# A change to a kernel

A Trainium2 kernel in raw Bass. Each change is traced through the code before it is run; then its result is given, and at the end why.

## The inputs

From the reference program:

~~~python
D_MODEL = 1024
BATCH = 1
SEQ = 512
DEPTH = 1
N_META = 16
SSM_WIDTH = 1024
SSM_GROUP = 16
SSM_GROUPS = SSM_WIDTH // SSM_GROUP
SSM_STATE = 64
DT_MIN = 1e-3
DT_MAX = 1e-1
HGRN_WIDTH = 1024
HGRN_HEAD_DIM = 128
HGRN_HEADS = HGRN_WIDTH // HGRN_HEAD_DIM
HGRN_CHUNK = 16
D_FF = 2816
CONV_WIDTH = 3
EPS = 1e-6
IN_COLS = SSM_WIDTH + 4 * HGRN_WIDTH + 2 * D_MODEL
GRID_W = 64
N_MEM = 256
HEAD_DIM = 64
NA_HEADS = 6
NA_WIDTH = NA_HEADS * HEAD_DIM
NA_WIN_ROWS = 8
NA_WIN_COLS = 16
RW_HEADS = 6
RW_WIDTH = RW_HEADS * HEAD_DIM
DECAY_LORA = 64
AAA_LORA = 64
GATE_LORA = 128
MEM_HEADS = 4
MEM_WIDTH = MEM_HEADS * HEAD_DIM
N_BRANCH = 3
N_EXPERTS = 16
EC_CAPACITY = 2
EXPERT_FF = 2 * D_MODEL
RMS_EPS = 1e-6
GN_EPS = 64e-5
IN_WIDTHS = (NA_WIDTH, NA_WIDTH, NA_WIDTH, RW_WIDTH, RW_WIDTH, RW_WIDTH, DECAY_LORA, AAA_LORA, GATE_LORA, MEM_WIDTH, D_MODEL, D_MODEL, D_MODEL)
D_IN = sum(IN_WIDTHS)
_drawn_inputs = setup_inputs
def setup_inputs(seed=0):
    out = dict(first_inputs(seed))
    for name, value in second_inputs(seed + 1).items():
        if name != "x":
            out[name + "_2"] = value
    return out
def setup_inputs(seed=0):
    import zlib
    import numpy as np
    out = dict(_drawn_inputs(seed))
    spreads = {}
    factors = {'ssm_lambda_re': 64.0,
     'ssm_b_re': 3.042,
     'ssm_b_im': 3.367,
     'ssm_c_re': 3.165,
     'ssm_c_im': 3.294,
     'hgrn_norm_g': 4.797,
     'ffn_norm_g': 2.764,
     'conv_b': 4.631,
     'norm_mix_g_2': 3.333,
     'norm_mem_g_2': 8.0,
     'na_rpb_2': 32.689,
     'rw_mu_w_2': 25.702,
     'rw_w2_2': 2.913,
     'rw_a0_2': 3.421,
     'rw_k_k_2': 55.52,
     'rw_k_a_2': 5.349,
     'rw_ln_g_2': 44.136,
     'rw_ln_b_2': 58.128,
     'norm_ffn_g_2': 11.905,
     'norm_final_g_2': 7.766}
    for name, (base, spread) in spreads.items():
        noise = np.random.default_rng([zlib.crc32(name.encode()), seed]).standard_normal(out[name].shape)
        drawn = base * np.exp(spread * noise) if base else spread * noise
        out[name] = jnp.asarray(drawn.astype(out[name].dtype))
    for name, factor in factors.items():
        out[name] = (out[name] * factor).astype(out[name].dtype)
    return out
~~~

## The kernel

This version passes the check below. Parts that the changes do not touch are left out, as marked.

~~~python
from contextlib import ExitStack
import itertools
import numpy as np
import concourse.bass as bass
from concourse import mybir
P = 128
ALU = mybir.AluOpType
ACT = mybir.ActivationFunctionType
F32 = mybir.dt.float32
X = mybir.AxisListType.X
D_MODEL = 1024
KT = D_MODEL // P
SEQ = 512
N_META = 16
LEN = SEQ + N_META
# ... lines 16 to 19 left out
def opener(nc, ctx, stage):
    free = sorted(nc.free_semaphores)
    half = len(free) // 2
# ... lines 23 to 30 left out
    def sb(name, shape, dt=F32):
        return ctx.enter_context(nc.sbuf_tensor(f"{stage}_{name}", shape, dt))
    def ps(name, shape):
        return ctx.enter_context(nc.psum_tensor(f"{stage}_{name}", shape, F32))
# ... lines 35 to 40 left out
    nc.tensor.matmul(to, w_high, x_low, start=start, stop=False)
    nc.tensor.matmul(to, w_low, x_high, start=False, stop=False)
    return nc.tensor.matmul(to, w_high, x_high, start=False, stop=stop)
def project_chain(nc, stage, steps, out_dram, x_first, w, w_high, w_low, res, e, x_raw, x_high, x_low, gain, gain_dram, sq_sum, w_next, w_next_high, w_next_low,
# ... lines 45 to 55 left out
    with ExitStack() as ctx:
# ... lines 57 to 81 left out
        w_ready = sem("w_ready")
# ... lines 83 to 87 left out
        stored = sem("stored")
# ... lines 89 to 103 left out
        with nc.Block() as block:
# ... lines 105 to 166 left out
            def _(act):
# ... lines 168 to 181 left out
                for g, (n, j) in enumerate(slots):
                    s = g % 2
                    _, _, epilogue, _, goes_to = steps[n]
                    if g + 1 < len(slots):
                        split_w_high(g + 1)
                    if j == 1 and n + 1 < len(steps) and steps[n + 1][0] is not None:
# ... lines 188 to 204 left out
                    if goes_to == "out":
                        act.dma_start(out_dram.rearrange("(m p) t -> p m t", p=P)[:, tiles(j)],
                                      res[:, tiles(j)]).then_inc(stored, 16)
# ... lines 208 to 225 left out
                act.wait_ge(stored, 16 * per_step)
            @block.vector
            def _(dve):
                def split_w_low(g):
# ... lines 230 to 233 left out
                    nc.vector.tensor_tensor(w_low[:, g % 2, 0:kt], w[:, g % 2, 0:kt], w_high[:, g % 2, 0:kt].bitcast(F32),
                                            ALU.subtract).then_inc(w_ready, 1)
                def split_x_low(n, k):
                    dve.wait_ge(x_high_ready, x_before[n] + k + 1)
                    nc.vector.tensor_tensor(x_lows[n % 2][:, k], (x_raw if n >= 1 else x_first)[:, k], x_highs[n % 2][:, k].bitcast(F32),
                                            ALU.subtract).then_inc(x_ready, 1)
# ... lines 240 to 243 left out
                for g, (n, j) in enumerate(slots):
                    s = g % 2
                    _, _, epilogue, _, goes_to = steps[n]
# ... lines 247 to 249 left out
                    if j == 1 and n + 1 < len(steps) and steps[n + 1][0] is not None:
# ... lines 251 to 256 left out
                    if n >= 1 and steps[n - 1][4] == "x":
# ... lines 258 to 262 left out
                    elif epilogue == "gate_add":
                        nc.vector.tensor_tensor(flat(gate[:, s]), y_of(s), flat(gate[:, s]), ALU.mult).then_inc(gated, 1)
                        dve.wait_ge(gated, sum(steps[i][2] == "gate_add" for i, _ in slots[:g + 1]))
# ... lines 266 to 269 left out
                    if goes_to == "x":
                        dve.wait_ge(x_high_ready, x_before[n + 1] + nm * (j + 1))
                        nc.vector.tensor_tensor(x_lows[(n + 1) % 2][:, tiles(j)], to,
                                                x_highs[(n + 1) % 2][:, tiles(j)].bitcast(F32),
                                                ALU.subtract).then_inc(x_ready, nm)
                    if goes_to == "out":
                        for k in range(nm * j, nm * j + nm):
                            dve.wait_ge(next_high_ready, k + 1)
                            nc.vector.scalar_tensor_tensor(x_low[:, k], res[:, k], gain[:, k:k + 1], x_high[:, k].bitcast(F32),
                                                           ALU.mult, ALU.subtract).then_inc(next_ready, 1)
# ... lines 280 to 288 left out
                        if j in (1, 2):
                            dve.wait_ge(w_next_high_ready, j)
                            nc.vector.tensor_tensor(w_next_low[:, j - 1], w_next[:, j - 1], w_next_high[:, j - 1].bitcast(F32),
                                                    ALU.subtract).then_inc(w_next_ready, 1)
def conv_gated_ffn(nc, stage, x_dram, x_high, x_low, sq_sum, w, w_high, w_low, w_up_dram, conv_w_dram, conv_b_dram, w_down_dram,
# ... lines 294 to 303 left out
    with ExitStack() as ctx:
# ... lines 305 to 316 left out
        w_ready = sem("w_ready")
# ... lines 318 to 329 left out
        out_ready = sem("out_ready")
# ... lines 331 to 345 left out
        with nc.Block() as block:
            @block.sync
            def _(sp):
                sp.dma_start(gains[:], gains_dram).then_inc(gains_loaded, 16)
                for n in range(4, items + 2):
                    s = n % 2
                    if n < items:
                        sp.wait_ge(w_ready, n - 3)
# ... lines 354 to 361 left out
                    if n >= FT + 3 and (n - FT - 3) % 2 == 0:
# ... lines 363 to 365 left out
                        else:
                            sp.wait_ge(out_ready, m - 1)
                        sp.dma_start(res_of(m), x_dram[m * P:(m + 1) * P, first:]).then_inc(res_loaded[m % 2], 16)
                sp.wait_ge(w_ready, items - 3)
# ... lines 370 to 372 left out
            def _(pe):
                for t in range(1, FT):
                    s = t % 2
                    if t >= 2:
                        pe.wait_ge(w_ready, t - 1)
                        pe.wait_ge(y_ready, t - 1)
                    for g in range(2):
                        for h in range(halves):
                            for k in range(kt):
                                tokens = slice(h * hw, (h + 1) * hw)
                                done = three_passes(nc, prod[:, s, g, h, 0:hw], w_high[:, s, g, k], w_low[:, s, g, k],
                                                    x_high[:, k, tokens], x_low[:, k, tokens], k == 0, k == kt - 1)
                    done.then_inc(prod_ready, 1)
                for n in range(FT, items):
                    m, half = divmod(n - FT, 2)
                    pe.wait_ge(w_ready, n - 1)
                    if half == 0:
                        if m < 2:
                            pe.wait_ge(y_ready, FT - 1 + m)
                        else:
                            pe.wait_ge(out_ready, m - 1)
                    high, low = piece_of(w_high, n % 2), piece_of(w_low, n % 2)
# ... lines 395 to 403 left out
            def _(act):
# ... lines 405 to 435 left out
                for m in range(kt):
                    if m < kt - 1:
                        split_w_high(FT + 2 * m + 2)
                    if m >= 1:
                        act.wait_ge(out_ready, m)
# ... lines 441 to 449 left out
            def _(dve):
                nc.vector.memset(y[:], 0.0).then_inc(consts_ready, 1)
                dve.wait_ge(consts_ready, 1)
                def split_w_low(n):
# ... lines 454 to 457 left out
                    if n < FT:
                        nc.vector.tensor_tensor(w_low[:, s], w[:, s], w_high[:, s].bitcast(F32), ALU.subtract).then_inc(w_ready, 1)
                    else:
                        nc.vector.tensor_tensor(piece_of(w_low, s), piece_of(w, s), piece_of(w_high, s).bitcast(F32),
                                                ALU.subtract).then_inc(w_ready, 1)
                def split_hidden_low(t):
                    dve.wait_ge(a_high_ready, t + 1)
                    nc.vector.tensor_tensor(a_low[:, t], hidden[:, t % 2], a_high[:, t].bitcast(F32), ALU.subtract).then_inc(a_ready, 1)
# ... lines 466 to 498 left out
                for m in range(kt):
                    if m < kt - 1:
                        split_w_low(FT + 2 * m + 2)
                    if m >= 1:
                        dve.wait_ge(next_high_ready, m)
                        nc.vector.scalar_tensor_tensor(next_low[:, m - 1], h[:, m - 1], gain_both[:, m - 1:m],
                                                       next_high[:, m - 1].bitcast(F32), ALU.mult, ALU.subtract).then_inc(next_low_ready, 1)
                    if m < kt - 1:
                        split_w_low(FT + 2 * m + 3)
                    else:
                        for n in range(2):
                            dve.wait_ge(first_high_ready, n + 1)
                            nc.vector.tensor_tensor(first_low[:, n], first_w[:, n], first_high[:, n].bitcast(F32),
                                                    ALU.subtract).then_inc(first_low_ready, 1)
                    dve.wait_ge(prod_ready, FT + 2 * m + 1)
                    dve.wait_ge(res_loaded[m % 2], 16 * (m // 2 + 1))
                    nc.vector.tensor_tensor(h[:, m], prod[:, m % 2, 0, 0, 0:TO], res_of(m), ALU.add).then_inc(out_ready, 1)
# ... lines 516 to 530 left out
GATE_TILES = 2 * D_MODEL // P
HALF_PAIRS = PAIRS // 2
COLS = CHUNKS
def in_and_s5_weights(nc, stage, x_dram, gain_dram, w_dram, lam_dram, b_dram, c_dram, d_dram, eye_dram, ident_dram, ident,
# ... lines 535 to 537 left out
    with ExitStack() as ctx:
# ... lines 539 to 543 left out
        w_high = sb("w_high", [P, 2, KT, P], F32R)
        w_low = sb("w_low", [P, 2, KT, P], F32R)
# ... lines 546 to 549 left out
        part, turned_in, scanned, state = chain_parts(-(-nc.sbuf_base // 32) * 32)
# ... lines 551 to 566 left out
        w_ready = sem("w_ready")
# ... lines 568 to 574 left out
        out_ready = sem("out_ready")
        stored = [sem(f"stored{s}") for s in range(2)]
# ... lines 577 to 608 left out
        with nc.Block() as block:
            @block.sync
            def _(sp):
                sp.dma_start(gain[:], gain_dram).then_inc(gain_loaded, 16)
                for n in range(IN_TILES):
                    if n >= 2:
                        sp.wait_ge(w_ready, n - 1)
# ... lines 616 to 621 left out
                    if S5_SLOT_U <= n < S5_SLOT_U + CHUNK:
                        j = n - S5_SLOT_U
                        for s in range(2):
                            sp.wait_ge(stored[s], 16)
# ... lines 626 to 640 left out
            def _(pe):
                def products(n):
                    s = n % 2
                    pe.wait_ge(w_ready, n + 1)
                    if n == 3:
                        pe.wait_ge(scale_log, 1)
                    elif n in (4, 5):
                        pe.wait_ge(out_ready, n - 3)
                    elif n >= 6:
                        pe.wait_ge(out_ready, n - 1)
                    for h in range(2):
                        tokens = slice(h * half_t, (h + 1) * half_t)
                        for k in range(KT):
                            if n == 0 and h == 0:
                                pe.wait_ge(x_ready, k + 1)
                            done = three_passes(nc, bank[:, banks_of(n) + h, 0:half_t], w_high[:, s, k], w_low[:, s, k],
# ... lines 657 to 718 left out
            def _(act):
# ... lines 720 to 733 left out
                def store(n):
                    act.wait_ge(out_ready, n + 1)
                    to = u_dram[n * P:(n + 1) * P, :] if n < KT else p_dram[(n - KT) * P:(n - KT + 1) * P, :]
                    act.dma_start(to, out[:, n % 2]).then_inc(stored[n % 2], 16)
# ... lines 738 to 784 left out
                for s in range(2):
                    act.wait_ge(stored[s], 16 * (IN_TILES // 2 - s))
            @block.vector
            def _(dve):
# ... lines 789 to 795 left out
                def mul_complex(o_re, o_im, x_re, x_im, w_re, w_im, w1, w2):
# ... lines 797 to 802 left out
                    nc.vector.tensor_tensor(o_re, o_re, w1, ALU.subtract).then_inc(setup, 1)
# ... lines 804 to 806 left out
                def times_in_place(re, im, w_re, w_im, w1, w2):
# ... lines 808 to 815 left out
                    nc.vector.tensor_tensor(re, re, w1, ALU.subtract).then_inc(setup, 1)
# ... lines 817 to 831 left out
                def coefficients():
# ... lines 833 to 850 left out
                    tt(co_im, co_im, t0, ALU.subtract)
                    tt(co_im, co_im, den, ALU.mult)
                    step(nc.vector.tensor_scalar(neg_im, a_im, -1.0, None, ALU.mult))
                def next_power(after, before, w_re, w_im, hf):
# ... lines 855 to 860 left out
                    nc.vector.tensor_tensor(after[:, RE], after[:, RE], tmp[:, IM], ALU.subtract).then_inc(setup, 1)
# ... lines 862 to 910 left out
                def split_w_low(n):
# ... lines 912 to 914 left out
                    nc.vector.tensor_tensor(w_low[:, n % 2], w[:, n % 2], w_high[:, n % 2].bitcast(F32),
                                            ALU.subtract).then_inc(w_ready, 1)
                def finish(n):
                    s = n % 2
                    dve.wait_ge(y_ready, n + 1)
                    if 2 <= n < IN_TILES - 1:
                        dve.wait_ge(stored[s], 16 * (n // 2))
# ... lines 922 to 924 left out
                    if n < KT:
                        nc.vector.tensor_tensor(
                            out[:, s].rearrange("p (t h c) -> p h c t", t=CHUNK, h=2),
                            y.rearrange("p h (c t) -> p h c t", t=CHUNK),
                            scale[:].rearrange("p h (c t) -> p h c t", t=CHUNK), ALU.mult).then_inc(out_ready, 1)
                    else:
                        to = out[:, s] if n < IN_TILES - 1 else last_out[:]
                        nc.vector.tensor_tensor(to.rearrange("p (h t) -> p h t", h=2), y, scale[:],
                                                ALU.mult).then_inc(out_ready, 1)
# ... lines 934 to 940 left out
                def first_states(m):
# ... lines 942 to 951 left out
                    nc.vector.tensor_tensor(turned_in[:, IM], part[:, RE, IM], part[:, IM, RE], ALU.subtract).then_inc(setup, 1)
# ... lines 953 to 965 left out
                    nc.vector.tensor_tensor(state[:, m, RE, :, 1:COLS + 1], part[:, RE, RE], part[:, IM, IM],
                                            ALU.subtract).then_inc(setup, 1)
# ... lines 968 to 1011 left out
                for k in range(KT):
# ... lines 1013 to 1015 left out
                    nc.vector.scalar_tensor_tensor(x_low[:, k], x_raw[:, k], gain[:, k:k + 1], x_high[:, k].bitcast(F32),
                                                   ALU.mult, ALU.subtract).then_inc(x_ready, 1)
# ... lines 1018 to 1037 left out
def s5_tail(nc, stage, u_dram, first_u, ident, wbt, toep, ca, s_mag, table, out_dram, early_loads, gate_w, gate_w_high, gate_w_low,
            last_dram, last_out, part, turned_in, scanned, state):
    GROUPS = 8
    with ExitStack() as ctx:
# ... lines 1042 to 1059 left out
        stored = [sem(f"stored{s}") for s in range(2)]
# ... lines 1061 to 1068 left out
        with nc.Block() as block:
            @block.sync
            def _(sp):
# ... lines 1072 to 1076 left out
                for m in range(KT):
# ... lines 1078 to 1082 left out
                    sp.dma_start(out_dram[m * P:(m + 1) * P, :], o[:, m % 2]).then_inc(stored[m % 2], 16)
                for s in range(2):
                    sp.wait_ge(stored[s], 16 * KT // 2)
# ... lines 1086 to 1137 left out
            def _(act):
# ... lines 1139 to 1142 left out
                for m in range(KT):
# ... lines 1144 to 1154 left out
                    if m >= 2:
                        act.wait_ge(stored[m % 2], 16 * (m // 2))
# ... lines 1157 to 1163 left out
            def _(dve):
# ... lines 1165 to 1169 left out
                for m in range(2, KT):
# ... lines 1171 to 1183 left out
                    nc.vector.tensor_tensor(turned_in[:, IM], part[:, RE, IM], part[:, IM, RE], ALU.subtract).then_inc(
# ... lines 1185 to 1198 left out
                    nc.vector.tensor_tensor(state[:, m % 2, RE, :, 1:COLS + 1], part[:, RE, RE], part[:, IM, IM],
                                            ALU.subtract).then_inc(state_ready, 1)
                    nc.vector.tensor_tensor(state[:, m % 2, IM, :, 1:COLS + 1], part[:, RE, IM], part[:, IM, RE],
                                            ALU.add).then_inc(state_ready, 1)
                for n in range(2):
                    dve.wait_ge(gate_w_high_ready, n + 1)
                    nc.vector.tensor_tensor(gate_w_low[:, n], gate_w[:, n], gate_w_high[:, n].bitcast(F32),
                                            ALU.subtract).then_inc(gate_w_ready, 1)
HEADS = 8
HCHUNK = 16
HCHUNKS = LEN // HCHUNK
def hgrn2(nc, stage, p_dram, first_f, lb, gain_dram, ident_dram, mask_dram, out_dram, x_high, x_low, x_scale, w_dram, w, w_high, w_low,
          gates_dram, og, v, next_loads, next_w, next_w_high, next_w_low):
    SUPER = 2 * HCHUNK
    tiles = [P] * (LEN // P) + ([LEN % P] if LEN % P else [])
    nt = len(tiles)
# ... lines 1215 to 1217 left out
    GROUP = 2 * nt
    LATE = GROUP + 1
    units = [(h, i) for h in range(HEADS) for i in range(nt)]
    U = len(units)
    with ExitStack() as ctx:
        sb, ps, sem = opener(nc, ctx, stage)
        later_f = sb("f", [P, HEADS - 2, LEN])
# ... lines 1225 to 1228 left out
        q = sb("q", [P, HEADS, LEN])
        logs = sb("logs", [P, HEADS, LEN])
# ... lines 1231 to 1234 left out
        before = sb("before", [P, 2, HCHUNKS])
        decay = sb("decay", [P, 2, per_head])
        resets = sb("resets", [P, LEN])
        low = sb("low", [P, 2, HEADS])
# ... lines 1239 to 1245 left out
        o_tok = sb("o_tok", [P, LATE + 2, P])
        o_scaled = sb("o_scaled", [P, 2, P])
        squares = sb("squares", [P, P])
        total = sb("total", [P, U])
        inverse = sb("inverse", [P, U])
# ... lines 1251 to 1254 left out
        f_loaded = {h: sem(f"f_loaded{h}") for h in range(2, HEADS)}
        qv_loaded = [sem(f"qv_loaded{h}") for h in range(HEADS)]
# ... lines 1257 to 1287 left out
        out_ready = sem("out_ready")
        stored = sem("stored")
# ... lines 1290 to 1295 left out
        w_ready = sem("w_ready")
        gate_made = sem("gate_made")
        gate_scaled = sem("gate_scaled")
        gate_stored = [sem(f"gate_stored{s}") for s in range(2)]
        def kv_of(j):
            return (bank[:, 2, 2 * P:3 * P], bank[:, 1, P:2 * P], bank[:, 4, 0:P], bank[:, 5, 0:P])[j]
        half_t = KEPT // 2
# ... lines 1303 to 1312 stand in the diff
            return first_f[:, h] if h < 2 else later_f[:, h - 2]
        def rows(part, h):
            at = part * D_MODEL + h * P
            return p_dram[at:at + P, :]
        def span(i):
            return slice(i * P, i * P + tiles[i])
        def states_before(n):
            return sum(per_tile for _, i in units[:n] if i < nt - 1)
        def kvs_through(n):
            return sum(1 for _, i in units[:n + 1] if i < nt - 1)
        def by_chunk(a):
            return a.rearrange("p (c t) -> p c t", t=HCHUNK)
        with nc.Block() as block:
            @block.sync
            def _(sp):
                def load_w(g):
                    sp.dma_start(w[:, g % 2].rearrange("p k m -> p (k m)"), w_dram[g * P:(g + 1) * P, :]).then_inc(w_loaded[g % 2], 16)
                for h in range(HEADS):
# ... lines 1331 to 1337 left out
                    if h >= 1:
                        sp.dma_start(q[:, h - 1], rows(0, h - 1)).then_inc(qv_loaded[h - 1], 16)
                        sp.dma_start(v[:, h - 1], rows(2, h - 1)).then_inc(qv_loaded[h - 1], 16)
                sp.dma_start(q[:, HEADS - 1], rows(0, HEADS - 1)).then_inc(qv_loaded[HEADS - 1], 16)
                sp.dma_start(v[:, HEADS - 1], rows(2, HEADS - 1)).then_inc(qv_loaded[HEADS - 1], 16)
                for h in range(HEADS):
# ... lines 1344 to 1350 stand in the diff
                        sp.dma_start(gates_dram[(g - 3) * P:(g - 2) * P, :], gate[:, (g - 3) % 2]).then_inc(gate_stored[(g - 3) % 2], 16)
                sp.wait_ge(exps_ready, 3 * HEADS)
                sp.wait_ge(qk_ready, QK_PARTS * HEADS)
                for n, (dst, src) in enumerate(next_loads):
                    sp.dma_start(dst, src).then_inc(next_loaded if n else next_w_loaded, 16)
                for h in range(HEADS - 2):
                    sp.wait_ge(out_ready, nt * (h + 1))
                    sp.dma_start(out_dram[h * P:(h + 1) * P, :], og[:, h]).then_inc(stored, 16)
# ... lines 1359 to 1367 stand in the diff
                    sp.wait_ge(gate_stored[s], 16 * GATE_TILES // 2)
            @block.scalar
            def _(act):
                act.wait_ge(bound_diff, 1)
                nc.scalar.activation(low[:, 0], low[:, 1], ACT.Sigmoid).then_inc(bound_sig, 1)
                def sigmoid(h):
# ... lines 1374 to 1376 left out
                def output_gate(h):
                    act.wait_ge(og_loaded, 16 * HEADS)
                    nc.scalar.activation(og[:, h], og[:, h], ACT.Silu).then_inc(gate_ready, 1)
# ... lines 1380 to 1402 left out
                def take_output(n):
# ... lines 1404 to 1409 left out
                    if n >= LATE + 2:
                        act.wait_ge(o_scaled_ready, n - LATE - 1)
                    nc.scalar.copy(o_tok[0:m, n % (LATE + 2)], bank[0:m, 3, 0:P]).then_inc(o_ready, 1)
# ... lines 1413 to 1417 left out
                def scale(n):
# ... lines 1419 to 1423 left out
                    nc.scalar.activation(o_scaled[0:m, n % 2], o_tok[0:m, n % (LATE + 2)], ACT.Copy,
# ... lines 1425 to 1439 left out
                for n in range(U + LATE):
                    if n + 2 < U:
                        copy_turned(n + 2)
                    if n < U:
# ... lines 1444 to 1446 left out
                    if n == U + 4:
                        act.wait_ge(next_w_loaded, 16)
                        nc.scalar.copy(next_w_high, next_w).then_inc(next_w_high_ready, 1)
                    if GROUP <= n <= U and n % GROUP == 0:
                        roots(n // GROUP - 1)
                    if n >= LATE:
                        scale(n - LATE)
                    for half in range(halves_through(n - 1), halves_through(n)):
                        if half % 2 and half // 2 + 2 < GATE_TILES:
# ... lines 1456 to 1465 left out
                    if n < U:
                        h, i = units[n]
                        if i == 1 and 1 <= h < HEADS - 1:
                            exponentials(h + 1)
            @block.gpsimd
            def _(pool):
                def prepare(h):
# ... lines 1473 to 1476 left out
                    if h >= 2:
                        pool.wait_ge(turn_made, nt * (h - 1))
                        pool.wait_ge(scores_made, nt * (h - 1))
                        pool.wait_ge(o_made, nt * (h - 1))
# ... lines 1481 to 1494 left out
                for h in range(HEADS):
                    prepare(h)
            @block.vector
            def _(dve):
# ... lines 1499 to 1505 left out
                nc.vector.tensor_tensor(low[:, 1], lb[:, 0], lb[:, 1], ALU.subtract).then_inc(bound_diff, 1)
# ... lines 1507 to 1521 left out
                def rests(h):
# ... lines 1523 to 1530 left out
                    nc.vector.tensor_tensor(by_chunk(logs[:, h]), ends[:, s].unsqueeze(2).broadcast_to([P, HCHUNKS, HCHUNK]),
                                            by_chunk(cum[:, s]), ALU.subtract).then_inc(rest_ready, 1)
# ... lines 1533 to 1541 left out
                def masked_scores(n):
                    m = tiles[units[n][1]]
                    dve.wait_ge(scores_made, n + 1)
                    if n >= 2:
                        dve.wait_ge(o_made, n - 1)
                    nc.vector.tensor_tensor(scores[0:m, n % 2, 0:m], bank[0:m, 2, 0:m], mask[0:m, 0:m], ALU.mult).then_inc(
                        scores_ready, 1)
                def chain(n):
                    h, i = units[n]
                    if i == nt - 1:
# ... lines 1552 to 1570 left out
                    of = slice(GROUP * g, GROUP * (g + 1))
                    nc.vector.reciprocal(inverse[:, of], inverse[:, of]).then_inc(inverted, 1)
                def finish(n):
                    h, i = units[n]
                    m = tiles[i]
                    dve.wait_ge(back_made, n + 1)
# ... lines 1577 to 1587 stand in the diff
                        dve.wait_ge(gate_stored[g % 2], 16 * (g // 2))
                    nc.vector.tensor_tensor(gate[:, g % 2, h * half_t:(h + 1) * half_t], bank[:, 6 + h, 0:half_t], gate_scale[:, h],
                                            ALU.mult).then_inc(gate_scaled, 1)
                bounded(0)
                bounded(1)
                running_sums(0)
                scale_gate(0, 0)
                rests(0)
                running_sums(1)
                scale_gate(0, 1)
                rests(1)
                pair_decays(0)
# ... lines 1600 to 1617 stand in the diff
                        dve.wait_ge(next_w_high_ready, 1)
                        nc.vector.tensor_tensor(next_w_low, next_w, next_w_high.bitcast(F32), ALU.subtract).then_inc(
                            next_w_ready, 1)
                    if 1 <= n < 3:
                        for h in range(2 + 3 * (n - 1), 5 + 3 * (n - 1)):
                            bounded(h)
                    if n < U:
                        h, i = units[n]
                        if i == 0 and 1 <= h < HEADS - 1:
                            running_sums(h + 1)
                        if i == 1 and 1 <= h < HEADS - 1:
# ... lines 1629 to 1639 stand in the diff
                    h, i = units[n]
                    m = tiles[i]
                    pe.wait_ge(qk_ready, QK_PARTS * h + 1)
                    pe.wait_ge(qv_loaded[h], 32)
                    if n >= 1:
                        pe.wait_ge(turn_ready, n)
# ... lines 1646 to 1658 left out
                def key_values(n):
# ... lines 1660 to 1662 left out
                    if i == nt - 1:
                        return
                    pe.wait_ge(scores_ready, n + 1)
                    pe.wait_ge(out_ready, max(0, n - LATE - 1))
# ... lines 1667 to 1691 left out
                def turn_back(n):
                    m = tiles[units[n][1]]
                    pe.wait_ge(o_scaled_ready, n + 1)
                    if n >= 1:
                        pe.wait_ge(out_ready, n)
                    nc.tensor.transpose(bank[:, 1, 0:m], o_scaled[0:m, n % 2], ident[0:m, 0:m]).then_inc(back_made, 1)
                def gate_products(first, last):
# ... lines 1699 to 1705 stand in the diff
                        done = three_passes(nc, bank[:, 6 + h, 0:half_t], w_high[:, g % 2, k], w_low[:, g % 2, k],
                                            x_high[:, k, tokens], x_low[:, k, tokens], k == 0, k == KT - 1)
                        if k == KT - 1:
                            done.then_inc(gate_made, 1)
                gate_products(0, first_groups)
                pe.wait_ge(params_loaded, 48)
# ... lines 1712 to 1716 left out
                for n in range(U + LATE + 1):
                    if n + 2 < U:
                        turn(n + 2)
                    gate_products(groups_through(n - 1), groups_through(n))
                    if n + 1 < U:
                        make_scores(n + 1)
                    if n >= LATE + 1:
                        turn_back(n - LATE - 1)
                    if n < U:
                        output(n)
                    if n + 1 < U:
# ... lines 1728 to 1746 left out
def attentions(nc, stage, na_q, na_k, na_v, first_bias, ident, mem_q_dram, mem_kv_dram, bias_dram, y_rw, w_dram, x_high, x_low, w, w_high, w_low):
# ... lines 1748 to 1752 left out
    U = len(pairs)
    NA_U = CT["na"] * QT
    v_tiles = [("na", t, j) for t in range(QT) for j in range(2)] + [("mem", 0, j) for j in range(2)]
    with ExitStack() as ctx:
# ... lines 1757 to 1765 left out
        low = sb("low", [P, U, 2])
        total = sb("total", [P, U, 2])
        inverse = sb("inverse", [P, U, 2])
# ... lines 1769 to 1801 left out
        with nc.Block() as block:
# ... lines 1803 to 1813 left out
            def _(pe):
# ... lines 1815 to 1874 left out
                for n in range(U):
                    if n + AHEAD < U:
                        scores(n + AHEAD)
                    if n + 1 < U:
# ... lines 1879 to 1881 left out
            def _(pool):
                for n in range(U):
# ... lines 1884 to 1888 left out
            def _(dve):
# ... lines 1890 to 1924 left out
                def split_rw_low(x):
                    dve.wait_ge(rw_high_ready, x + 1)
                    k = len(outs) + x
                    nc.vector.tensor_tensor(x_low[:, k], y_rw[:, x], x_high[:, k].bitcast(F32), ALU.subtract).then_inc(rw_low_ready, 1)
                def split_w_low():
                    dve.wait_ge(w_high_ready, 1)
                    nc.vector.tensor_tensor(w_low[:, 0], w[:, 0], w_high[:, 0].bitcast(F32), ALU.subtract).then_inc(w_low_ready, 1)
                def split_low(o):
                    kind, c = outs[o]
                    dve.wait_ge(x_high_ready, o + 1)
                    nc.vector.tensor_tensor(x_low[:, o], y[kind][:, c], x_high[:, o].bitcast(F32), ALU.subtract).then_inc(x_low_ready, 1)
                for n in range(U):
                    if n + AHEAD < U:
                        soften(n + AHEAD)
                    if n + AHEAD - 1 < U:
                        weigh(n + AHEAD - 1)
                    finish(n)
                    if n >= QT and n % QT == 2:
                        split_low(n // QT - 1)
# ... lines 1944 to 1947 left out
                split_low(len(outs) - 1)
            @block.scalar
            def _(act):
# ... lines 1951 to 1979 left out
                for n in range(U):
                    if n + AHEAD - 1 < U:
                        exponentials(n + AHEAD - 1)
                    if n + 1 < U:
# ... lines 1984 to 2032 left out
def front(nc, stage, h, gains, gain_both, gain_squared, first_high, first_low, w_dram, par_dram, mu_l_dram, lora_dram, ident_dram, x_high, x_low, scale, ident, raw, raw_l, out,
          ar, bh, kh, v, bonus, ends, lat_g, x_dram, p_dram, w, w_high, w_low, masks_dram, tri_dram, lowers, flats, sweep):
# ... lines 2035 to 2037 left out
    with ExitStack() as ctx:
# ... lines 2039 to 2071 left out
        w_ready = sem("w_ready")
# ... lines 2073 to 2079 left out
        out_ready = sem("out_ready")
        x_made = sem("x_made")
        x_stored = sem("x_stored")
        stored = [sem(f"stored{s}") for s in range(2)]
# ... lines 2084 to 2130 left out
        with nc.Block() as block:
            @block.sync
            def _(sp):
# ... lines 2134 to 2142 left out
                for n in range(2, tiles + 2):
                    if n >= 4:
                        sp.wait_ge(w_ready, n - 3)
# ... lines 2146 to 2186 left out
            def _(pe):
                def products(n):
                    s = n % 2
                    high, low = (first_high, first_low) if n < 2 else (w_high, w_low)
# ... lines 2191 to 2195 left out
                    if n >= 2:
                        pe.wait_ge(w_ready, n - 1)
                    if n >= 4:
                        pe.wait_ge(out_ready, n - 3)
# ... lines 2200 to 2265 left out
            def _(act):
# ... lines 2267 to 2284 left out
                def store(n):
                    m = n - RW_TILES
                    act.wait_ge(out_ready, n + 1)
                    act.dma_start(p_dram[m * P:(m + 1) * P, :], out[:, m % 2]).then_inc(stored[m % 2], 16)
                def prepare(d, i):
                    if i == 0:
# ... lines 2291 to 2295 left out
                        act.wait_ge(out_ready, FRONT_K + RW_X)
# ... lines 2297 to 2318 left out
                    if i == 3:
                        act.wait_ge(out_ready, FRONT_R + RW_X)
# ... lines 2321 to 2323 left out
                        if d == 1:
                            act.wait_ge(out_ready, FRONT_GATE + 1)
# ... lines 2326 to 2341 left out
                    if i == 9:
                        act.wait_ge(out_ready, FRONT_V + RW_X)
# ... lines 2344 to 2372 left out
                for s in range(2):
                    act.wait_ge(stored[s], 16 * ((tiles - RW_TILES + 1 - s) // 2))
            @block.vector
            def _(dve):
# ... lines 2377 to 2381 left out
                def split_x_low(k):
                    dve.wait_ge(x_high_ready, 1)
                    nc.vector.scalar_tensor_tensor(x_low[:, k], h[:, k], gain_both[:, k:k + 1], x_high[:, k].bitcast(F32),
                                                   ALU.mult, ALU.subtract).then_inc(x_low_ready, 1)
                def split_w_low(n):
# ... lines 2387 to 2389 left out
                    nc.vector.tensor_tensor(w_low[:, n % 2], w[:, n % 2], w_high[:, n % 2].bitcast(F32),
                                            ALU.subtract).then_inc(w_ready, 1)
# ... lines 2392 to 2407 left out
                def finish(n):
# ... lines 2409 to 2422 left out
                    else:
                        m = n - RW_TILES
                        to = out[:, m % 2]
                        if m >= 2:
                            dve.wait_ge(stored[m % 2], 16 * (m // 2))
                    nc.vector.tensor_tensor(to, bank[:, n % 4], scale[:], ALU.mult).then_inc(out_ready, 1)
# ... lines 2429 to 2569 left out
def rwkv7(nc, stage, ar, bh, kh, v, bonus, ends, lat_g, ident, par_dram, g2_dram, masks_dram, eyes_dram, tri_dram, x_high, x_low, scale,
          w_dram, mem_dram, mem_gain_dram, p_dram, kv_dram, mem, mem_high, mem_low, na_loads, w, w_high, w_low, flat, sweep):
    T = SEQ
    TM = N_MEM
    groups = [(d, i) for d in range(2) for i in range(T // P)]
    G = len(groups)
    heads_all = 2 * RW_X
    kv_tiles = range(SIDE_FIRST, SIDE_FIRST + MEM_TILES)
    with ExitStack() as ctx:
# ... lines 2579 to 2616 left out
        w_ready = sem("w_ready")
        side_made = sem("side_made")
        out_ready = sem("out_ready")
        stored = [sem(f"stored{s}") for s in range(2)]
# ... lines 2621 to 2663 left out
        def tile_of(g):
            d, i = groups[g]
# ... lines 2666 to 2699 left out
        with nc.Block() as block:
            @block.sync
            def _(sp):
                def load_w(n):
                    if n > 2:
                        sp.wait_ge(w_ready, n - 2)
# ... lines 2706 to 2734 left out
            def _(act):
# ... lines 2736 to 2740 left out
                def store(n):
                    act.wait_ge(out_ready, n + 1)
                    to, made = stores_to(n)
                    act.dma_start(to, made).then_inc(stored[n % 2], 16)
# ... lines 2745 to 2836 left out
                for s in range(2):
                    act.wait_ge(stored[s], 16 * ((SIDE_TILES + 1 - s) // 2))
            @block.tensor
            def _(pe):
                def side(slot):
                    for q in range(SIDE_UPTO[slot], SIDE_UPTO[slot + 1]):
                        n, k = divmod(q, KT)
                        s = n % 2
                        if k == 0:
                            if n >= 1:
                                pe.wait_ge(w_ready, n)
                            if n >= 2:
                                pe.wait_ge(out_ready, n - 1)
# ... lines 2850 to 2852 left out
                        if n in kv_tiles:
                            done = three_passes(nc, bank[:, s, 0:TM], w_high[:, s, k], w_low[:, s, k], mem_high[:, k],
                                                mem_low[:, k], k == 0, k == KT - 1)
                        else:
                            done = three_passes(nc, bank[:, s], w_high[:, s, k], w_low[:, s, k], x_high[:, k], x_low[:, k],
# ... lines 2858 to 3019 left out
            def _(dve):
# ... lines 3021 to 3139 left out
                def rest(s, d):
# ... lines 3141 to 3185 left out
def merge_and_router(nc, stage, x_high, x_low, w, w_high, w_low, gate_dram, x_dram, w_dram, gain_dram, router_dram, constants,
# ... lines 3187 to 3192 left out
    with ExitStack() as ctx:
# ... lines 3194 to 3210 left out
        w_ready = sem("w_ready")
# ... lines 3212 to 3378 left out
def expert_ffn(nc, stage, acc, xg, router_parts, square_sums, select, ident, slots, gain, late_parts, first_down, gate_dram, up_dram,
# ... lines 3380 to 3390 left out
    GROUP = P // 4
    with ExitStack() as ctx:
# ... lines 3393 to 3454 left out
        stored = sem("stored")
# ... lines 3456 to 3864 left out
def two_blocks(nc, d, out_dram):
# ... lines 3866 to 3881 left out
    with ExitStack() as keep:
# ... lines 3883 to 3917 left out
        with nc.sbuf_tensor("hgrn_early", [P, early_place // 4 + 6 * D_MODEL + 2 * LEN + 2 * HEADS - nc.sbuf_base // 4], F32), \
                nc.sbuf_tensor("hgrn_og", [P, HEADS, LEN], F32) as og, \
                nc.sbuf_tensor("hgrn_v", [P, HEADS, LEN], F32) as v:
# ... lines 3921 to 3932 left out
    with ExitStack() as keep:
# ... lines 3934 to 3939 left out
        w_high = keep.enter_context(nc.sbuf_tensor("ffn_w_high", [P, 2, 2, KT, P], F32R))
        w_low = keep.enter_context(nc.sbuf_tensor("ffn_w_low", [P, 2, 2, KT, P], F32R))
# ... lines 3942 to 3945 left out
        with nc.sbuf_tensor("merge_e", [P, 2, 2, KEPT], F32) as merge_e, \
                nc.sbuf_tensor("merge_early", [P, merge_end // 4 - nc.sbuf_base // 4], F32):
# ... lines 3948 to 3966 left out
    with late, ExitStack() as keep:
        x_high, x_low = next_high, next_low
        keep.enter_context(nc.sbuf_tensor("front_x_room", [P, 2 * KT * SEQ + (x_place - nc.sbuf_base) // 4], F32))
# ... lines 3970 to 3983 left out
        with ExitStack() as recurrent:
            def kept(name, *shape, dt=F32):
                return recurrent.enter_context(nc.sbuf_tensor(f"rw_{name}", [P, *shape], dt))
# ... lines 3987 to 3997 left out
            w_low = kept("w_low", 2, KT, P, dt=F32R)
# ... lines 3999 to 4013 left out
        w_high = keep.enter_context(nc.sbuf_tensor("merge_2_w_high", [P, 2, KT, P], F32R))
        w_low = keep.enter_context(nc.sbuf_tensor("merge_2_w_low", [P, 2, KT, P], F32R))
        attentions(nc, "att", na_q, na_k, na_v, first_bias, ident, q_mem, kv, d["na_bias"], bonus, d["w_merge_2"], x_high, x_low, w, w_high, w_low)
        def kept_late(name, shape):
            return late.enter_context(nc.sbuf_tensor(name, shape, F32, side="right"))
# ... lines 4019 to 4026 left out
        late_parts = [kept_late("scatter", [P, 2, SEQ]), kept_late("hot_aff", [P, 2, SEQ // P, 2, CAPACITY]),
                      kept_late("ye", [P, 2, 512]),
                      late.enter_context(nc.sbuf_tensor("hot_odd", [P, SEQ // P, 4 * CAPACITY], mybir.dt.float32r, side="right"))]
# ... lines 4030 to 4117 left out
~~~

## The check

Each version is built for the chip and then run in the instruction-level simulator with its race detector on. The run must end, and the outputs must be finite and agree with the reference within bounds. A version can fail by a data race, a semaphore race, a deadlock, NaN or inf, wrong values, a read of memory that it has not written, or a refusal by the build. The simulator fills memory that was never written with NaN and refuses most reads of bytes that still belong to an earlier tile.

## Change 1, to the kernel above

~~~diff
--- before.py
+++ after.py
@@ -1303,10 +1303,11 @@
         gate_scale = x_scale[:].rearrange("p h t -> p (h t)")[:, SKIP:].rearrange("p (h t) -> p h t", h=2)
         groups = 2 * KT
         first_groups = 2 * groups
-        steps = U + LATE - 4
+        tail_groups = 3 * (LATE + 1)
+        unit_groups = GATE_TILES * groups - first_groups - tail_groups
         def groups_through(n):
-            rest = GATE_TILES * groups - first_groups
-            return first_groups + min(rest, max(0, n + 1) * rest // steps)
+            within = unit_groups * min(max(0, n + 1), U) // U
+            return first_groups + within + tail_groups * max(0, n + 1 - U) // (LATE + 1)
         def halves_through(n):
             return groups_through(n) // KT
         def f(h):
@@ -1344,7 +1345,7 @@
                     sp.dma_start(og[:, h], rows(3, h)).then_inc(og_loaded, 16)
                 for g in range(3, GATE_TILES):
                     if g >= 4:
-                        sp.wait_ge(w_ready, g - 3)
+                        sp.wait_ge(w_ready, 2 * (g - 3))
                     load_w(g)
                     if g >= 3:
                         sp.wait_ge(gate_scaled, 2 * (g - 2))
@@ -1359,9 +1360,10 @@
                 for g in range(GATE_TILES - 3, GATE_TILES):
                     sp.wait_ge(gate_scaled, 2 * (g + 1))
                     sp.dma_start(gates_dram[g * P:(g + 1) * P, :], gate[:, g % 2]).then_inc(gate_stored[g % 2], 16)
-                for h in range(HEADS - 2, HEADS):
-                    sp.wait_ge(out_ready, nt * (h + 1))
-                    sp.dma_start(out_dram[h * P:(h + 1) * P, :], og[:, h]).then_inc(stored, 16)
+                    if g != GATE_TILES - 2:
+                        h = HEADS - 2 if g == GATE_TILES - 3 else HEADS - 1
+                        sp.wait_ge(out_ready, nt * (h + 1))
+                        sp.dma_start(out_dram[h * P:(h + 1) * P, :], og[:, h]).then_inc(stored, 16)
                 sp.wait_ge(next_loaded, 16 * (len(next_loads) - 1))
                 sp.wait_ge(stored, 16 * HEADS)
                 for s in range(2):
@@ -1577,11 +1579,12 @@
                     dve.wait_ge(gate_ready, h + 1)
                     nc.vector.scalar_tensor_tensor(og[:, h, span(i)], bank[:, 1, 0:m], gain[:, 0:1], og[:, h, span(i)],
                                                    ALU.mult, ALU.mult).then_inc(out_ready, 1)
-                def split_low(g):
+                def split_low(g, half):
                     dve.wait_ge(w_high_ready, g - 1)
                     dve.wait_ge(gate_made, 2 * (g - 1))
-                    nc.vector.tensor_tensor(w_low[:, g % 2], w[:, g % 2], w_high[:, g % 2].bitcast(F32), ALU.subtract).then_inc(
-                        w_ready, 1)
+                    ks = slice(KT // 2 * half, KT // 2 * (half + 1))
+                    nc.vector.tensor_tensor(w_low[:, g % 2, ks], w[:, g % 2, ks], w_high[:, g % 2, ks].bitcast(F32),
+                                            ALU.subtract).then_inc(w_ready, 1)
                 def scale_gate(g, h):
                     dve.wait_ge(gate_made, 2 * g + h + 1)
                     if g >= 2 and h == 0:
@@ -1600,18 +1603,21 @@
                 pair_decays(1)
                 dve.wait_ge(params_loaded, 48)
                 scale_gate(1, 0)
-                split_low(2)
+                split_low(2, 0)
+                split_low(2, 1)
                 scale_gate(1, 1)
                 masked_scores(0)
                 for n in range(U + LATE + 1):
                     if n < U:
                         chain(n)
+                    for half in range(halves_through(n - 1), halves_through(n)):
+                        scale_gate(half // 2, half % 2)
+                    if n + 1 < U:
+                        masked_scores(n + 1)
                     if GROUP < n <= U + 1 and n % GROUP == 1:
                         inverses(n // GROUP - 1)
-                    if n + 1 < U:
-                        masked_scores(n + 1)
-                    if n == 2:
-                        split_low(3)
+                    if n in (2, 3):
+                        split_low(3, n - 2)
                     if n >= LATE + 1:
                         finish(n - LATE - 1)
                     if n == U + 5:
@@ -1629,11 +1635,10 @@
                             rests(h + 1)
                         if i == 2 and 1 <= h < HEADS - 1:
                             pair_decays(h + 1)
-                    for half in range(halves_through(n - 1), halves_through(n)):
-                        scale_gate(half // 2, half % 2)
-                    for half in range(halves_through(n - 3), halves_through(n - 2)):
-                        if half % 2 and half // 2 + 2 < GATE_TILES:
-                            split_low(half // 2 + 2)
+                    for part in range(2):
+                        for half in range(halves_through(n - 2 - part), halves_through(n - 1 - part)):
+                            if half % 2 and half // 2 + 2 < GATE_TILES:
+                                split_low(half // 2 + 2, part)
             @block.tensor
             def _(pe):
                 def turn(n):
@@ -1699,7 +1704,7 @@
                     for at in range(first, last):
                         g, h, k = at // groups, at // KT % 2, at % KT
                         if at % groups == 0 and g >= 2:
-                            pe.wait_ge(w_ready, g - 1)
+                            pe.wait_ge(w_ready, 2 * (g - 1))
                         if k == 0 and g >= 1:
                             pe.wait_ge(gate_scaled, 2 * g + h - 1)
                         tokens = slice(SKIP + h * half_t, SKIP + (h + 1) * half_t)
~~~

### Trace

1. The hunks, in order.
- Helpers: `steps` goes; `tail_groups` and `unit_groups` come in, and `groups_through` is rewritten. It drives `halves_through` on ACT and DVE and `gate_products` on PE (banks 6 and 7).
- SP gate loop: the wait before `load_w(g)` goes from `w_ready >= g - 3` to `2 * (g - 3)`.
- SP tail: the last two `og` stores are interleaved with the last three gate stores (`out_ready`, `gate_scaled`, `stored`).
- `split_low(g, half)`: writes 4 of the 8 k-slices of `w_low[:, g % 2]`, one `w_ready` increment per half.
- DVE prologue: `split_low(2, 0)` and `split_low(2, 1)`.
- DVE loop: `scale_gate` moves up to sit after `chain(n)`, `masked_scores(n + 1)` goes before `inverses`, and `split_low(3)` is spread over n = 2 and n = 3.
- DVE loop end: the later splits run part 0 one step and part 1 two steps after the trigger.
- PE: the wait at a new weight tile becomes `w_ready >= 2 * (g - 1)`.

2. Constants. KT = 1024/128 = 8. LEN = 528, so `tiles` is four of 128 and one of 16, and nt = 5. U = 8*5 = 40, GROUP = 10, LATE = 11, GATE_TILES = 16, `groups` = 16, `first_groups` = 32. `tail_groups` = 3*12 = 36 and `unit_groups` = 256 - 32 - 36 = 188.

3. `groups_through`. n = -1 or lower gives 32. n = 0: 32 + 188//40 = 36. n = 1: 32 + 376//40 = 41. n = 2: 32 + 564//40 = 46. n = 3: 32 + 752//40 = 50. n = 4: 32 + 940//40 = 55. n = 39: 220. n = 50: 220 + 33 = 253. n = 51: 256. PE and DVE both loop to `U + LATE` = 51, so all 256 groups and all 32 halves are covered. ACT stops at n = 50; the last half with a successor tile is 27 (224 groups), reached at n = 41. Coverage is complete.

4. `w_ready` totals. Tiles 2 to 15 give two increments each. After both parts of tile g the count is 2*(g - 1), which is what PE asks. SP reloads slot g % 2 after tile g - 2, so 2*(g - 3) is exact. All increments come from DVE in program order, so no second engine can satisfy a count. The two k ranges, 0:4 and 4:8, cover the slot, and both operands stay in the same full partitions. Sizes and operand legality hold.

5. SP tail. g = 13 is followed by h = 6, g = 14 by no `og` store, g = 15 by h = 7. That is still 8 `stored` increments of 16 and the same gate stores. Does the wait `out_ready >= 35` after gate 13 block progress? It delays the store of gate 14. `scale_gate` waits for a slot's previous store: for g = 15 the wait is `gate_stored[1] >= 16 * 7`, which needs tile 13's store, issued before the `og` wait. For g = 14 it needs tile 12's store, issued in the g = 15 trip of the earlier SP loop. Neither sits behind the new wait.

6. Regular later splits. Let tile g's trigger, 16*(g - 1) groups, be reached in step s. Parts run at the end of DVE steps s + 1 and s + 2. PE starts tile g only when 16g + 1 groups are scheduled, at least 13 more than were scheduled in step s (at most 16(g - 1) + 4). At no more than 5 groups a step that needs three further steps, so PE meets the wait at s + 3 or later. DVE's step s + 2 needs, on the printed lines, only PE work through s + 2. These splits arrive in time.

7. Tile 3 is special: its trigger half is 3, below `halves_through(-1)` = 4, so the regular loop never issues it. It depends solely on
`if n in (2, 3): split_low(3, n - 2)`.
Part 0 is in DVE step 2, part 1 in DVE step 3. When does PE need it? PE step 3 calls `gate_products(groups_through(2), groups_through(3))` = (46, 50). The range holds `at` = 48, where g = 3 and 48 % 16 = 0, so PE waits `w_ready >= 4`. The count so far is 2 for tile 2 and 1 for tile 3 part 0, that is 3. The fourth increment must come from DVE step 3.

8. DVE step 3 in order: `chain(3)`; then `scale_gate` for halves 46//8 = 5 to 50//8 = 6, so half 5, `scale_gate(2, 1)`, waiting `gate_made >= 6`. PE's groups 46 and 47 finish that half before `at` = 48, so this can pass. Next is `masked_scores(4)`, which begins with `dve.wait_ge(scores_made, n + 1)`, here 5. Only after it comes `split_low(3, 1)`.

9. Who raises `scores_made` to 5? The PE loop reads
`gate_products(groups_through(n - 1), groups_through(n))`
`if n + 1 < U:`
`make_scores(n + 1)`.
Unit 4's scores are issued in PE step 3, after the gate products. The loop issues units 1, 2, ... one per step, with unit 0 before it. The pool's wait `scores_made, nt * (h - 1)` agrees with one increment per unit. At the start of PE step 3 the count is 4.

10. Could the two queues slip past each other? PE stops at `at` = 48 on `w_ready >= 4` and cannot reach `make_scores(4)`. DVE stops in `masked_scores(4)` on `scores_made >= 5` and cannot reach `split_low(3, 1)`. Each engine has its own instruction stream and synchronizes through semaphores, as the Trainium skill's architecture overview states, and matmuls stay in program order. Printed increments of `w_ready` come from DVE alone. No other printed line can break the cycle. If `chain(3)` were itself held up, DVE would be earlier still, which does not help.

11. Contrast with the earlier form: there the whole of `split_low(3)` came in DVE step 2, whose `masked_scores(3)` needs only `make_scores(3)` of PE step 2. The old count for n = 3 was 32 + 4*224//47 = 51, also past 48, so the old split had to be done in step 2. The second half has moved one step too far.

12. Remaining places. The moved `scale_gate` waits on groups that PE issues before `make_scores(n + 1)`, so that reorder alone makes no cycle. `inverses` after `masked_scores` touches different buffers. ACT's `w_high` split lines are left out and the cycle does not rest on them.

13. Weighing: the cycle between PE at group 48 and DVE at `masked_scores(4)` exists on every schedule, as it follows from program order and counts 3 against 4 and 4 against 5. No race or wrong value appears earlier in the traced lines. The forecast is a hang early in the `hgrn2` stage.

Verdict before the run: it deadlocks (chance of passing: 3 in 100).

### Result

The version deadlocked.

~~~text
DeadlockException: Deadlock detected!
simulate(): machine quiescent with 5 timeline(s) still parked — deadlock:
  Core 0: DVE waits for PE, PE waits for DVE.
  Core 0: DVE is stuck at I-5181 (EventSemaphore, just before kernel.py:1549): hgrn_scores_made (Sem134) is 4 and must be >= 5. PE I-6208 (Matmult, kernel.py:1661) would add 1, but comes 9 instructions after I-6197, where PE is stuck; 35 more instructions would add to it.
  Core 0: PE is stuck at I-6197 (EventSemaphore, just before kernel.py:41): hgrn_w_ready (Sem155) is 3 and must be >= 4. DVE I-5185 (TensorTensor, kernel.py:1586) would add 1, but comes 3 instructions after I-5181, where DVE is stuck; 24 more instructions would add to it.
  Core 0: SP is stuck at I-4218 (DMACopy, kernel.py:1330): hgrn_w_ready (Sem155) is 3 and must be >= 4. DVE I-5185 (TensorTensor, kernel.py:1586) would add 1, but comes 3 instructions after I-5181, where DVE is stuck; 24 more instructions would add to it.
  Core 0: ACT is stuck at I-4376 (EventSemaphore, just before kernel.py:1410): hgrn_o_made (Sem138) is 3 and must be >= 4. PE I-6220 (Matmult, kernel.py:1694) would add 1, but comes 15 instructions after I-6197, where PE is stuck; 36 more instructions would add to it.
  Core 0: PL is stuck at I-4979 (EventSemaphore, just before kernel.py:1483): hgrn_k_ready (Sem124) is 2 and must be >= 3. DVE I-5230 (TensorScalarPtr, kernel.py:1526) would add 1, but comes 30 instructions after I-5181, where DVE is stuck; 5 more instructions would add to it.
~~~

## Trying a fix

Steps 7 to 10 found this fault: DVE I-5181 is `masked_scores(4)` with `hgrn_scores_made` at 4 of 5, PE I-6197 is the tile 3 wait with `hgrn_w_ready` at 3 of 4, and I-5185 is `split_low(3, 1)`, placed behind I-5181. SP, ACT and PL are held in consequence.

~~~diff
--- before.py
+++ after.py
@@ -1613,10 +1613,12 @@
                     for half in range(halves_through(n - 1), halves_through(n)):
                         scale_gate(half // 2, half % 2)
+                    if n == 3:
+                        split_low(3, 1)
                     if n + 1 < U:
                         masked_scores(n + 1)
                     if GROUP < n <= U + 1 and n % GROUP == 1:
                         inverses(n // GROUP - 1)
-                    if n in (2, 3):
-                        split_low(3, n - 2)
+                    if n == 2:
+                        split_low(3, 0)
                     if n >= LATE + 1:
                         finish(n - LATE - 1)
~~~

The second half now comes before `masked_scores(4)`. DVE had already passed `chain(3)` and `scale_gate(2, 1)`, and part 0 had met the same two waits, so `w_ready` reaches 4 and PE can issue `make_scores(4)`. Counts and the order of increments stay the same. Later splits keep a step of margin, and the tail's stores form no cycle. What remains is a wait in a left-out ACT line that the new group schedule might upset. Chance of passing: 88 in 100.

The patched version passed the check.

The run confirms that `split_low(3, 1)` ahead of `masked_scores(4)` ends the deadlock, and that no further fault showed in the simulator; the patched version was not run on a chip. It cures the fault and keeps the two halves in separate steps. It gives up no order that could have happened: PE issues `make_scores(4)` only after its tile 3 wait, so `masked_scores(4)` can never pass before that half is done. Both halves at the `n == 2` place would also serve, since they wait for the same two counts.

## Why change 1 failed

The deciding rule comes from the code: two in-order streams must not have crossed waits. Before the change, `split_low(3)` stood whole in DVE step 2, ahead of every DVE wait on work that PE issues after its tile 3 wait. A chip would hang too: the Trainium skill's page on debugging hangs lists unsatisfiable semaphore waits as a cause.

The trace in hindsight. Steps 7 to 10 decided it, and the run of the failing version bears them out. The message's totals also agree with a recount: 3 + 1 + 24 = 28 `w_ready` increments for tiles 2 to 15, and 4 + 1 + 35 = 40 `scores_made` increments for the 40 units.

Step 9 took unit 0's scores before the loop from left-out lines; the reported 4 bears it out. Step 12's remark on `inverses` also rests on left-out lines. Step 11 puts the limit too early when it says that the old split had to be done in step 2 and that the second half has moved one step too far. The patched version leaves that half in step 3 and passes, so the fault is its place behind `masked_scores(4)`, not the step itself. The patched version keeps the new SP tail, the halved regular splits, the moved `scale_gate` and the later `inverses`, and it passes, which agrees with steps 5, 6 and 12 as far as the simulator goes.

To carry over. When a producer's work is split over loop steps and its consumer waits for the full count, find the consumer's first step under the new schedule, and check that the last part is issued before any wait on work which the consumer's engine issues after its own wait. Treat hand-placed first trips, such as tile 3 here, separately from the regular rule.
